# A change to a kernel

A Trainium2 kernel in raw Bass. Each change is traced through the code before it is run; then its result is given, and at the end why.

## The inputs

From the reference program:

~~~python
D_MODEL = 1024
BATCH = 1
SEQ = 256
DEPTH = 2
MEM_LEN = 256
EPS = 1e-6
SB_HEADS = 8
SB_HEAD_DIM = 64
SB_WIDTH = SB_HEADS * SB_HEAD_DIM
SB_BLOCK = 128
GLA_HEADS = 4
GLA_DK = 64
GLA_DV = 128
GLA_KW = GLA_HEADS * GLA_DK
GLA_VW = GLA_HEADS * GLA_DV
GLA_GATE_RANK = 16
GLA_GATE_TAU = 16.0
GLA_CHUNK = 64
CA_HEADS = 4
CA_HEAD_DIM = 128
CA_WIDTH = CA_HEADS * CA_HEAD_DIM
N_BRANCH = 3
IN_SPLITS = (SB_WIDTH, SB_WIDTH, SB_WIDTH, GLA_KW, GLA_KW, GLA_VW, GLA_GATE_RANK, GLA_VW, CA_WIDTH, N_BRANCH * D_MODEL)
IN_WIDTH = 3 * SB_WIDTH + 2 * GLA_KW + 2 * GLA_VW + GLA_GATE_RANK + CA_WIDTH + N_BRANCH * D_MODEL
D_FF = 2816
N_EXPERTS = 8
TOP_K = 2
D_FF_EXPERT = 3584
N_DENSE = (DEPTH + 1) // 2
N_MOE = DEPTH // 2
kernel_name = 'hybrid_sb_gla_memxattn_moe_trunk'
_drawn_inputs = setup_inputs
def setup_inputs(seed: int = 0) -> dict:
    key = jax.random.key(seed)
    ks = jax.random.split(key, 24)
    f32 = jnp.float32
    L = DEPTH
    def nrm(k, shape, fan_in):
        return jax.random.normal(k, shape, f32) * (fan_in ** -0.5)
    def gain(k, shape):
        return 1.0 + 0.1 * jax.random.normal(k, shape, f32)
    return {
        'x': jax.random.normal(ks[0], (BATCH, SEQ, D_MODEL), f32),
        'mem': jax.random.normal(ks[1], (BATCH, MEM_LEN, D_MODEL), f32),
        'mix_norm_g': gain(ks[2], (L, D_MODEL)),
        'w_in': nrm(ks[3], (L, D_MODEL, IN_WIDTH), D_MODEL),
        'sb_q_g': gain(ks[4], (L, SB_HEAD_DIM)),
        'sb_k_g': gain(ks[5], (L, SB_HEAD_DIM)),
        'gla_a_up': nrm(ks[6], (L, GLA_GATE_RANK, GLA_KW), GLA_GATE_RANK),
        'gla_a_b': 0.1 * jax.random.normal(ks[7], (L, GLA_KW), f32),
        'gla_o_g': gain(ks[8], (L, GLA_DV)),
        'ca_q_g': gain(ks[9], (L, CA_HEAD_DIM)),
        'ca_k_g': gain(ks[10], (L, CA_HEAD_DIM)),
        'mem_norm_g': gain(ks[11], (L, D_MODEL)),
        'w_mem_kv': nrm(ks[12], (L, D_MODEL, 2 * CA_WIDTH), D_MODEL),
        'w_br_sb': nrm(ks[13], (L, SB_WIDTH, D_MODEL), SB_WIDTH),
        'w_br_gla': nrm(ks[14], (L, GLA_VW, D_MODEL), GLA_VW),
        'w_br_ca': nrm(ks[15], (L, CA_WIDTH, D_MODEL), CA_WIDTH),
        'w_out': nrm(ks[16], (L, D_MODEL, D_MODEL), D_MODEL),
        'ffn_norm_g': gain(ks[17], (L, D_MODEL)),
        'ff_w_gate_up': nrm(ks[18], (N_DENSE, D_MODEL, 2 * D_FF), D_MODEL),
        'ff_w_down': nrm(ks[19], (N_DENSE, D_FF, D_MODEL), D_FF),
        'moe_w_router': nrm(ks[20], (N_MOE, D_MODEL, N_EXPERTS), D_MODEL),
        'moe_w_gate_up': nrm(ks[21], (N_MOE, N_EXPERTS, D_MODEL, 2 * D_FF_EXPERT), D_MODEL),
        'moe_w_down': nrm(ks[22], (N_MOE, N_EXPERTS, D_FF_EXPERT, D_MODEL), D_FF_EXPERT),
    }
def setup_inputs(seed=0):
    import zlib
    import numpy as np
    out = dict(_drawn_inputs(seed))
    spreads = {}
    factors = {'ca_q_g': 2.844}
    for name, (base, spread) in spreads.items():
        noise = np.random.default_rng([zlib.crc32(name.encode()), seed]).standard_normal(out[name].shape)
        drawn = base * np.exp(spread * noise) if base else spread * noise
        out[name] = __import__('jax').numpy.asarray(drawn.astype(out[name].dtype))
    for name, factor in factors.items():
        out[name] = (out[name] * factor).astype(out[name].dtype)
    return out
~~~

## The kernel

This version passes the check below. Parts that the changes do not touch are left out, as marked.

~~~python
from contextlib import ExitStack
import concourse.bass as bass
from concourse import mybir
F32 = mybir.dt.float32
F32R = mybir.dt.float32r
I32 = mybir.dt.int32
U32 = mybir.dt.uint32
ALU = mybir.AluOpType
ACT = mybir.ActivationFunctionType
AX = mybir.AxisListType
P = 128
SEQ, DM, MEM = 256, 1024, 256
NT = SEQ // P
# ... lines 14 to 16 left out
BW = 512
SB_HEADS, SB_DH = 8, 64
GLA_HEADS, GLA_DK, GLA_DV, GLA_CHUNK, GATE_RANK, GATE_TAU = 4, 64, 128, 64, 16, 16.0
CA_HEADS, CA_DH = 4, 128
# ... lines 21 to 33 left out
EXP_RAW, LOAD = 21, 3
# ... lines 35 to 38 left out
FF_BLOCKS = [(c, min(BW, D_FF - c)) for c in range(0, D_FF, BW)]
FF_PARTS = [FF_BLOCKS[:3], FF_BLOCKS[3:]]
FF_KT = 3 * BW // P
STEP = [(c, min(DM, D_EXP - c)) for c in range(0, D_EXP, DM)]
STEPS = len(STEP)
GU = [KT * 2 * w // EXP_SLAB for _, w in STEP]
DN = [w // P * DM // EXP_SLAB for _, w in STEP]
EXP_SLABS = sum(GU) + sum(DN)
SINGLE_SLOTS = 2
SINGLE = SINGLE_SLOTS * EXP_SLABS
# ... lines 49 to 54 stand in the diff
TURN = (EXP_RAW - SINGLE) % FIRST_RAW
def blocks_of(i):
    return BLOCKS_AT[i] if type(i) is int and i < len(BLOCKS_AT) else FEW_BLOCKS
def column(n):
    return slice(n, n + 1) if type(n) is int else bass.ds(n, 1)
def is_first(i):
    return type(i) is int and i == 0
WIDE_BLOCKS, FEW_BLOCKS = 3, 2
CAP, FEW = WIDE_BLOCKS * LANE, FEW_BLOCKS * LANE
BLOCKS_AT = (3, 2, 3, 2, 3, 3, 2)
FEW_SLOTS = EXPERTS - BLOCKS_AT.count(WIDE_BLOCKS)
RANK_OF_SLOT = (0, 1, 5, 2, 6, 7, 3, 4)
OVER = 6
# ... lines 68 to 86 left out
def product_table(w_in, w_mem_kv, w_br, w_out, ff_gu, ff_down):
    table = []
    def add(name, layer, kind, lhs, slabs, width, banks, taker):
        p = Product(name, layer, kind, lhs, slabs, width, banks, taker)
        p.first = sum(len(q.slabs) for q in table)
        p.end = p.first + len(slabs)
        p.before = [q for q in table if q.banks & banks][-3:]
# ... lines 94 to 98 left out
    def cols(name, layer, w, c, width, lhs, taker, pair=None):
# ... lines 100 to 108 left out
        add(name, layer, "cols", lhs, slabs, width, pairs[pair], taker)
    def rows(name, layer, w, r, n, lhs, banks):
        slabs = [w[r + P * k:r + P * (k + 1), :] for k in range(n)]
        add(name, layer, "rows", lhs, slabs, DM, banks, "rows")
    for l in range(LAYERS):
        cols("mem_k", l, w_mem_kv[l], 0, BW, "xt0", "act")
        for name, c in (("sb_q", C_SBQ), ("sb_k", C_SBK), ("sb_v", C_SBV)):
            cols(name, l, w_in[l], c, BW, "xt1", "act")
        cols("mem_v", l, w_mem_kv[l], BW, BW, "xt0", "act")
        for name, c, width in (("gla_qk", C_GQK, BW), ("ca_q", C_CAQ, BW), ("gla_v", C_GV, BW),
                               ("gla_a", C_GA, GATE_RANK), ("gla_r", C_GR, BW)):
            cols(name, l, w_in[l], c, width, "xt1", "act")
# ... lines 121 to 125 left out
        if l == 0:
            for part in FF_PARTS:
                for c, width in part:
                    cols("ff_gate", l, ff_gu, c, width, "xt0", "act", 0)
                    cols("ff_up", l, ff_gu, D_FF + c, width, "xt0", "dve", 1)
                rows("ff_down", l, ff_down, part[0][0], sum(x[1] for x in part) // P, "ht", four)
    [p for p in table if p.name == "ff_gate"][0].set_groups([GROUP], {0})
    return table
def trunk(nc, x_in, mem_in, mix_norm_g, w_in, sb_q_g, sb_k_g, gla_a_up, gla_a_b, gla_o_g, ca_q_g,
# ... lines 135 to 143 left out
    with ExitStack() as ctx:
        def sb(name, shape, dt=F32):
            return ctx.enter_context(nc.sbuf_tensor(name, shape, dt))
        def sem(name):
            return ctx.enter_context(nc.semaphore(name))
        xs = sb("xs", [P, NT, DM])
        head_gains = sb("head_gains", [P, LAYERS, 5])
        ms = sb("ms", [P, 8])
        rstd = sb("rstd", [P, 8])
        hms, hrs = sb("hms", [P, 16]), sb("hrs", [P, 16])
        half = sb("half", [P, 16])
        nms, nrstd = sb("nms", [P, NT]), sb("nrstd", [P, NT])
        mem_rstd = sb("mem_rstd", [P, NT])
        ident = sb("ident", [P, P])
        neg_tri = sb("neg_tri", [P, P])
        neg_one = sb("neg_one", [P, P])
        rev_tri = sb("rev_tri", [P, P])
        slot_i = sb("slot_i", [1, 1 + EXPERTS + OVER], I32)
        topu = sb("topu", [P, NT, EXPERTS], U32)
        route_w = sb("route_w", [P, KT, EXPERTS])
        route_g = sb("route_g", [P, KT])
        hn = sb("hn", [P, NT, DM])
        with ExitStack() as trunk_only:
            def early(name, shape, dt=F32):
                return trunk_only.enter_context(nc.sbuf_tensor(name, shape, dt))
            qT = early("qT", [P, 4, SEQ])
            kT = early("kT", [P, 4, SEQ])
# ... lines 171 to 176 left out
            cqT = early("cqT", [P, CA_HEADS, SEQ])
# ... lines 178 to 186 left out
            xt0 = early("xt0", [P, 2, KT, SEQ], F32R)
            tri = early("tri", [P, 2, P], F32R)
            a_up = early("a_up", [BIAS + 1, LAYERS, GLA_HEADS * GLA_DK])
            gaT = early("gaT", [BIAS + 1, SEQ])
            cum_tri = early("cum_tri", [P, P])
        exp_raw = sb("exp_raw", [P, EXP_RAW, EXP_SLAB])
        yf = sb("yf", [P, 2, WIDE_BLOCKS * OUT], F32R)
        hs = sb("hs", [P, WIDE_BLOCKS * STEP[0][1] // LANES])
# ... lines 195 to 201 stand in the diff
        route_s = hf[:, 1, 512:768].rearrange("p (t c) -> p t c", t=NT)
        route_pick = small[:, 0:EXPERTS]
        exp_slots = [exp_raw[:, n, :] for n in range(EXP_RAW)] + [exp_extra[:, :]]
        route_x = exp_raw[:, 19, :].rearrange("p (t k c) -> p t k c", t=NT, k=KT)
# ... lines 206 to 208 left out
        ht = r1[:, 0:2 * FF_KT * SEQ].rearrange("p (s k t) -> p s k t", s=2, k=FF_KT)
# ... lines 210 to 222 left out
        ecT, einvT = view(1024, 2, SEQ), view(1536, 2, SEQ)
        erev, kend = view(2048, NT, 256), view(2560, NT, 256)
        qdT, kiT = view(3072, 2, SEQ), view(3584, 2, SEQ)
# ... lines 226 to 229 left out
        pT = view(2048, NT, CA_HEADS, SEQ)
        utri, ones = neg_tri, neg_one
        iota_c = rev_tri
        def sm(a, *dims):
# ... lines 234 to 236 left out
            v = small[:, a:a + n]
# ... lines 238 to 240 left out
        picks = small[:, 32:64].rearrange("p (c t e) -> p c t e", c=2, t=NT)
# ... lines 242 to 246 left out
        count, key, rank, cap, few = (sm(240 + 8 * i, E) for i in range(5))
        base = sm(288, OVER)
        pos, comb = sm(296, NT, E), sm(312, NT, E)
        ahead_of = sm(328, E, E)
# ... lines 251 to 257 stand in the diff
        raw_ready = [sem(f"raw_ready{i}") for i in range(RAW)]
        hi_ready, lo_ready, slab_used = sem("hi_ready"), sem("lo_ready"), sem("slab_used")
        taken = {"act": sem("act_took"), "dve": sem("dve_took"), "rows": sem("tile_took")}
        tile_done, left_done = sem("tile_done"), sem("left_done")
        side_ready, side_free = sem("side_ready"), sem("side_free")
# ... lines 263 to 307 left out
        def place(i, j):
            n = i * EXP_SLABS + j if type(i) is int else SINGLE
            return PLACES[(n + TURN) % FIRST_RAW if n < SINGLE else j % EXP_RAW]
# ... lines 311 to 321 left out
        def token_column(i, b):
            if is_first(i):
                return (b + 1) * BW
            return DM + (BW if type(i) is int and i == 1 else 0) + b * OUT
        def banks_before(i):
            known = min(i, len(BLOCKS_AT)) if type(i) is int else len(BLOCKS_AT)
            return sum(len(token_banks(n, b)) for n, b in enumerate(BLOCKS_AT[:known])) + (i - known)
        def lanes_wide(s):
            return STEP[s][1] // LANES
        def hidden_chunks(s):
            return lanes_wide(s) // LANE
        def gate_up(s, h, blocks):
            w = lanes_wide(s)
            return pa[:, 0:blocks * BW].rearrange("p (b c) -> p b c", c=BW)[:, :, h * w:(h + 1) * w]
# ... lines 336 to 341 stand in the diff
            return w_raw[:, j % RAW, :]
        def by_rows(a):
            return a.rearrange("p (k c) -> p k c", k=KT)
        def stacked(s):
# ... lines 346 to 351 left out
        def in_order(side_work, product, alone):
# ... lines 353 to 364 left out
            for p in table:
# ... lines 366 to 371 left out
                elif p.name in ("branch0", "branch1", "branch2"):
                    finish({"branch0": "sb", "branch1": "gla", "branch2": "ca"}[p.name])
# ... lines 374 to 384 left out
        def side_names(p):
            return {"mem_k": ["head"], "sb_q": ["head"], "sb_k": ["head"], "ca_q": ["head"],
                    "sb_v": ["sb"], "gla_r": ["gla", "ca"], "ff_up": ["ff"]}.get(p.name, [])
        NORMED = ("mem_k", "sb_q", "sb_k", "ca_q")
        def split_slabs(p, splits_until, side, take, edge):
            for g, group in enumerate(p.groups):
                s = p.first + group[0] + 1 + AHEAD
                splits_until(s)
                if g not in p.by_tile:
                    side()
                    continue
                if g == 0:
                    edge("first")
# ... lines 398 to 443 left out
        def hidden_tile(p):
            c = [q for q in table if q.name == "ff_up"].index(p)
            part = [x for x in FF_PARTS if FF_BLOCKS[c] in x][0]
            return (FF_BLOCKS[c][0] - part[0][0]) // P
        @block.sync
        def _(sp):
# ... lines 450 to 504 left out
            def expert_slabs(e, i):
                end = EXP_SLABS if type(i) is int else END
                for j in range(0, end, LOAD):
                    sp.wait_ge(slab_used, i * EXP_SLABS + (PRE + j + LOAD - EXP_RAW))
                    n, at = j % EXP_RAW, place(i, j)
# ... lines 510 to 518 left out
            first = first_slabs()
            for s, src in enumerate(flat):
                if s == 2:
                    sp.dma_start(xs[:, :, :], tokens).then_inc(x_loaded, 16)
# ... lines 523 to 550 left out
            for t in range(NT):
                sp.wait_ge(added, slots * NT + (t + 1))
                sp.dma_start(result[:, t, :], xs[:, t, :]).then_inc(stored, 16)
            sp.wait_ge(stored, NT * 16)
        @block.gpsimd
        def _(pool):
            steps = 0
            def link(ins):
                nonlocal steps
                steps += 1
                ins.then_inc(pool_step, 1)
                pool.wait_ge(pool_step, steps)
# ... lines 563 to 652 left out
            def sb_work(l):
                for c in range(SB_HEADS // 2):
                    k = 4 * l + c
                    pool.wait_ge(sb_uu, k + 1)
                    link(pool.affine_select(out=sb_u[:, :, 0:P], in_=sb_u[:, :, 0:P],
                                            compare_op=ALU.is_gt, fill=0.0, base=0,
                                            pattern=[[0, 2], [1, P]], channel_multiplier=-1))
                    pool.affine_select(out=sb_u[:, :, SEQ:SEQ + P], in_=sb_u[:, :, SEQ:SEQ + P],
                                       compare_op=ALU.is_gt, fill=0.0, base=0,
                                       pattern=[[0, 2], [1, P]], channel_multiplier=-1)\
# ... lines 663 to 668 left out
                    link(pool.affine_select(out=sb_w[:, :, 0:P], in_=sb_w[:, :, 0:P],
                                            compare_op=ALU.is_gt, fill=0.0, base=0,
                                            pattern=[[0, 2], [1, P]], channel_multiplier=-1))
                    pool.affine_select(out=sb_w[:, :, SEQ:SEQ + P], in_=sb_w[:, :, SEQ:SEQ + P],
                                       compare_op=ALU.is_gt, fill=0.0, base=0,
                                       pattern=[[0, 2], [1, P]], channel_multiplier=-1)\
# ... lines 675 to 679 left out
            def gla_work(l):
# ... lines 681 to 689 left out
                pool.affine_select(out=scT, in_=scT, compare_op=ALU.is_ge, fill=0.0, base=0,
                                   pattern=[[0, 8], [1, P]], channel_multiplier=-1)\
# ... lines 692 to 706 left out
            def side_work(p):
                l = p.layer
                for name in side_names(p):
                    yield name, (head_work() if name == "head" else sb_work(l) if name == "sb"
# ... lines 711 to 717 left out
            link(pool.tensor_tensor(route_pick, ident[:, 0:E], ident[:, LANE:LANE + E], ALU.add))
            for g in range(2, LANES):
                link(pool.tensor_tensor(route_pick, route_pick, ident[:, g * LANE:g * LANE + E],
                                        ALU.add))
            pool.tensor_tensor(route_pad[:, :, 0:E], route_w[:, :, :],
                               route_g[:, :].unsqueeze(2).broadcast_to([P, KT, E]), ALU.mult)\
                .then_inc(route_folded, 1)
            link(pool.memset(ones[:, :], 1.0))
            link(pool.memset(utri[:, :], 1.0))
            link(pool.affine_select(out=utri[:, :], in_=utri[:, :], compare_op=ALU.is_gt, fill=0.0,
                                    base=0, pattern=[[1, P]], channel_multiplier=-1))
# ... lines 729 to 735 stand in the diff
            link(pool.iota(order, pattern=[[1, OVER]], base=1, channel_multiplier=0,
                           allow_small_or_imprecise_dtypes=True))
            pool.iota(iota_e, pattern=[[1, E]], base=0, channel_multiplier=0,
                      allow_small_or_imprecise_dtypes=True).then_inc(r_const, 1)
            inverse_root()
        @block.scalar
        def _(act):
            steps = 0
            def link(ins):
                nonlocal steps
                steps += 1
                ins.then_inc(act_step, 1)
                act.wait_ge(act_step, steps)
# ... lines 749 to 769 left out
            def square(src, t, last=False):
                if last and t == 0:
                    act.wait_ge(turn_lo, turns)
                elif last:
                    act.wait_ge(route_act, 1)
                    act.wait_ge(route_dve, 1)
                dump = ps[:, (1 - t) * DM:(2 - t) * DM] if last else gates[:, t, :]
# ... lines 777 to 838 left out
            def bank(p, t):
# ... lines 840 to 843 left out
            def product(p, side, finish):
# ... lines 845 to 867 left out
                if p.name == "gla_a":
                    at = min(p.banks) * BW
# ... lines 870 to 901 left out
            def sb_work(l):
                for c in range(SB_HEADS // 2):
# ... lines 904 to 926 left out
                    act.activation(ot[0][:, 0, c, :], ps[:, 0:SEQ], ACT.Copy).then_inc(sb_hi, 1)
# ... lines 928 to 1032 left out
            def expert(i, blocks, blocks_ago, blocks_next):
# ... lines 1034 to 1036 left out
                for s in range(STEPS):
                    used += GU[s]
                    act.wait_ge(slab_used, used)
                    if s > 0 or not is_first(i):
                        act.wait_ge(e_turned, i * STEPS + s)
# ... lines 1042 to 1055 left out
        def _(dve):
            steps = 0
            def link(ins):
                nonlocal steps
                steps += 1
                ins.then_inc(dve_step, 1)
                dve.wait_ge(dve_step, steps)
# ... lines 1063 to 1082 left out
            def mean_square(t):
                dve.wait_ge(norm_sq, norms + t + 1)
                dve.tensor_scalar(nms[:, t:t + 1], nms[:, t:t + 1], 1.0 / DM, EPS, ALU.mult,
                                  ALU.add).then_inc(norm_ms, 1)
# ... lines 1087 to 1179 left out
            def take(p, t):
# ... lines 1181 to 1187 left out
                if last_out(p) and t == NT - 1:
                    dve.wait_ge(left_done, 1)
                    dve.tensor_tensor(xs[:, t, LEFT], pa[:, t * DM:t * DM + BW],
                                      xs[:, t, LEFT], ALU.add).then_inc(route_sum, 1)
# ... lines 1192 to 1196 left out
                    dve.tensor_tensor(xs[:, t, RIGHT], pa[:, t * DM + BW:(t + 1) * DM],
                                      xs[:, t, RIGHT], ALU.add).then_inc(route_sum, 1)
# ... lines 1199 to 1202 left out
                if p.name == "out" and t == NT - 1:
# ... lines 1204 to 1206 left out
                    dve.tensor_tensor(xs[:, t, RIGHT], pa[:, t * DM + BW:(t + 1) * DM],
                                      xs[:, t, RIGHT], ALU.add).then_inc(taken["rows"], 1)
# ... lines 1209 to 1253 left out
            def mean_squares(n, dh, ms):
# ... lines 1255 to 1261 left out
                dve.tensor_scalar(ms[:, 0:NT * n], ms[:, 0:NT * n], 1.0 / dh, EPS, ALU.mult,
                                  ALU.add).then_inc(head_ms, 1)
# ... lines 1264 to 1291 left out
            def sb_work(l):
                for c in range(SB_HEADS // 2):
# ... lines 1294 to 1297 left out
                    dve.scalar_tensor_tensor(out=sb_u, in0=z, scalar=0.0, in1=sb_e, op0=ALU.max,
                                             op1=ALU.add).then_inc(sb_uu, 1)
# ... lines 1300 to 1320 left out
            def gla_work(l):
# ... lines 1322 to 1336 left out
                for t in range(NT):
                    v = ps[:, t * BW:(t + 1) * BW].rearrange("p (a b t) -> p a b t", a=2, b=2)
                    cols = slice(t * P, (t + 1) * P)
# ... lines 1340 to 1347 left out
                for c in range(3):
# ... lines 1349 to 1353 left out
                    last = (c + 1) * GLA_CHUNK - 1
# ... lines 1355 to 1375 left out
                dve.tensor_tensor(go, go, gr[:, :, :], ALU.mult).then_inc(gla_scaled, 1)
# ... lines 1377 to 1380 left out
                for t in range(NT):
                    cols = slice(t * P, (t + 1) * P)
# ... lines 1383 to 1391 left out
            def ca_work(l):
# ... lines 1393 to 1405 left out
                dve.tensor_tensor(probs, probs, rstd[:, 0:n].unsqueeze(2).broadcast_to([P, n, MEM]),
                                  ALU.mult).then_inc(ca_scaled, 1)
# ... lines 1408 to 1427 left out
            def ff_work(width, k0):
# ... lines 1429 to 1432 left out
                for t in range(NT):
                    cols = slice(t * P, (t + 1) * P)
# ... lines 1435 to 1466 left out
            dve.tensor_tensor(assign, pick1, pick2, ALU.add).then_inc(r_assign, 1)
# ... lines 1468 to 1478 left out
            def turn_tokens(i, blocks):
                for n, part in enumerate(token_banks(i, blocks)):
                    at, w = token_column(i, part[0]), len(part) * OUT
# ... lines 1482 to 1487 left out
            dve.tensor_tensor(wd, wd, nrstd[:, :], ALU.mult).then_inc(r_gap, 1)
            def slot_tables():
# ... lines 1490 to 1492 left out
                link(dve.scalar_tensor_tensor(out=key, in0=count, scalar=float(E), in1=iota_e,
                                              op0=ALU.mult, op1=ALU.add))
# ... lines 1495 to 1498 left out
                link(dve.tensor_reduce(rank, ahead_of, AX.X, ALU.add))
                link(dve.tensor_scalar(few, rank, 1.0, None, ALU.is_ge))
                link(dve.scalar_tensor_tensor(out=few, in0=rank, scalar=float(FEW_SLOTS), in1=few,
                                              op0=ALU.is_le, op1=ALU.mult))
                link(dve.tensor_scalar(cap, few, float(FEW - CAP), float(CAP), ALU.mult, ALU.add))
                link(dve.tensor_tensor(excess, count, cap, ALU.subtract))
                link(dve.tensor_scalar(over, excess, 0.0, None, ALU.is_gt))
                for n in range(1, -(-(SEQ - FEW) // FEW)):
                    link(dve.scalar_tensor_tensor(out=over, in0=excess, scalar=float(n * FEW),
                                                  in1=over, op0=ALU.is_gt, op1=ALU.add))
                link(dve.tensor_tensor_scan(oidx, over, ozero, 0.0, ALU.add, ALU.add))
                link(dve.tensor_scalar(slotf[:, 0:1], oidx[:, E - 1:E], float(E), None, ALU.add))
# ... lines 1511 to 1519 left out
                link(dve.tensor_tensor(spare, spare, mtmp[:, 0:OVER, :], ALU.mult))
                link(dve.tensor_tensor(mtmp, mk, iota_e.unsqueeze(1).broadcast_to(every_slot),
                                       ALU.mult))
                link(dve.tensor_reduce(slotf[:, 1:1 + SLOTS], mtmp, AX.X, ALU.add))
                dve.tensor_copy(slot_i[0:1, :], slotf[0:1, :]).then_inc(r_table, 1)
                dve.wait_ge(r_wd, 1)
                link(dve.tensor_scalar(w1, wd, 1.0, None, ALU.add))
                link(dve.reciprocal(w1, w1))
                link(dve.tensor_tensor(w2, w1, wd, ALU.mult))
                link(dve.tensor_tensor(pick1, pick1, w1.unsqueeze(2).broadcast_to([P, NT, E]),
                                       ALU.mult))
                link(dve.tensor_tensor(pick2, pick2, w2.unsqueeze(2).broadcast_to([P, NT, E]),
                                       ALU.mult))
                link(dve.tensor_tensor(comb, pick1, pick2, ALU.add))
                link(dve.tensor_scalar(start_at, before, 1.0, float(-FEW), ALU.add, ALU.mult))
                link(dve.tensor_tensor(start_at, start_at, cap, ALU.add))
                link(dve.tensor_tensor(mtmp[:, 0:OVER, :], spare,
                                       start_at.unsqueeze(1).broadcast_to(three), ALU.mult))
                link(dve.tensor_reduce(base, mtmp[:, 0:OVER, :], AX.X, ALU.add))
                link(dve.scalar_tensor_tensor(out=base, in0=order, scalar=float(FEW), in1=base,
                                              op0=ALU.mult, op1=ALU.add))
                for t in range(NT):
                    link(dve.tensor_tensor(mtmp, mk, pos[:, t:t + 1, :].broadcast_to(every_slot),
                                           ALU.mult))
                    link(dve.tensor_reduce(slot_pos[:, t, 0:SLOTS], mtmp, AX.X, ALU.add))
                    link(dve.tensor_tensor(slot_pos[:, t, E:SLOTS], slot_pos[:, t, E:SLOTS], base,
                                           ALU.subtract))
                    link(dve.tensor_tensor(mtmp, mk, comb[:, t:t + 1, :].broadcast_to(every_slot),
                                           ALU.mult))
                    link(dve.tensor_reduce(slot_comb[:, t, 1:1 + SLOTS], mtmp, AX.X, ALU.add))
                name_positions(0)
                dve.wait_ge(pos_ready, 1)
                name_tokens(1)
            def name_tokens(i):
                for t in range(NT):
                    dve.tensor_scalar(sel[:, t, :], iota_c[:, 0:CAP], slot_pos[:, t, column(i)],
                                      None, ALU.is_equal).then_inc(sel_ready, 1)
# ... lines 1557 to 1574 stand in the diff
                name_positions(i + 1)
                if not is_first(i):
                    name_tokens(i + 1)
            def output_lo(n, blocks):
                dve.wait_ge(y_hi, n)
                dve.tensor_tensor(yf[:, 1, 0:blocks * OUT], ps[:, 0:blocks * OUT],
                                  yf[:, 0, 0:blocks * OUT].bitcast(F32), ALU.subtract)\
                    .then_inc(y_ready, 1)
            def expert(i, blocks, blocks_ago, blocks_next):
# ... lines 1584 to 1586 left out
                for s in range(STEPS):
# ... lines 1588 to 1591 left out
                    dve.wait_ge(e_silu, i * STEPS + (s + 1))
                    dve.tensor_tensor(hidden_rows(s, blocks), gate_up(s, 1, blocks),
                                      hidden_rows(s, blocks), ALU.mult).then_inc(e_h, 1)
                    dve.wait_ge(e_h, i * STEPS + (s + 1))
                    n = blocks * lanes_wide(s)
                    dve.transpose(hf[:, s % 2, 0:n], hs[:, 0:n]).then_inc(e_turned, 1)
# ... lines 1598 to 1605 left out
            slots = dve.value_load(slot_i[0:1, 0:1], min_val=EXPERTS, max_val=SLOTS)
            for i in range(1, len(BLOCKS_AT)):
                expert(i, blocks_of(i), blocks_of(i - 1), blocks_of(i + 1))
            with dve.Fori(len(BLOCKS_AT), slots) as i:
# ... lines 1610 to 1620 stand in the diff
            frees = 0
            def enter():
                nonlocal frees
                if frees:
# ... lines 1625 to 1628 left out
            def turn_tokens(normed, banks, t, first=False):
# ... lines 1630 to 1635 left out
                src = start_x[t] if first else hn[:, t, :]
# ... lines 1637 to 1641 left out
            def idle_turns(n, bank):
                for _ in range(n):
                    pe.matmul(pa[:, bank * BW:bank * BW + P], ident[:, :], ident[:, :], start=True,
# ... lines 1645 to 1709 left out
            def product(p, side, finish):
# ... lines 1711 to 1730 left out
                def multiply(n, tiles):
# ... lines 1732 to 1743 left out
                    for kk in range(per):
                        k = n * per + kk
                        for t in tiles:
                            hi, lo = (lhs[:, h, k, t * P:(t + 1) * P] for h in range(2))
                            for c in range(0, p.width, BW):
                                w = min(BW, p.width - c)
                                at = kk * p.width + c
# ... lines 1751 to 1757 left out
                def multiply_halves(group, t):
                    for c in range(2):
                        for i, n in enumerate(group):
                            s = p.first + n
                            hi, lo = (lhs[:, h, n, t * P:(t + 1) * P] for h in range(2))
                            at = slice(c * BW, (c + 1) * BW)
# ... lines 1764 to 1774 left out
                for g, group in enumerate(p.groups):
# ... lines 1776 to 1781 left out
                    for t in range(NT):
# ... lines 1783 to 1789 left out
                        for i, n in enumerate(group):
                            ins = multiply(n, [t])
                            last = n == group[-1]
# ... lines 1793 to 1824 left out
            def mm(dst, a, b, start, stop):
                return pe.matmul(dst, a, b, start=start, stop=stop, skip_group_check=True)
# ... lines 1827 to 1865 left out
            def gla_work(l):
# ... lines 1867 to 1895 left out
                for b in range(2):
                    for t in range(NT):
                        for h in range(2):
                            r = slice(h * GLA_DK, (h + 1) * GLA_DK)
                            cols = slice(t * P, (t + 1) * P)
                            at = (2 + h) * BW + (b * NT + t) * P
                            mm(ps[:, at:at + P], kiT[r, b, cols], qdT[r, b, cols],
                               b == 0 and t == 0, True)
                for c in range(3):
                    t, r = c // 2, slice((c % 2) * GLA_CHUNK, (c % 2 + 1) * GLA_CHUNK)
                    for b in range(2):
                        for h in range(2):
                            head = 2 * b + h
                            at = (c % 2) * BW + (c // 2) * 256 + b * GLA_DV
# ... lines 1910 to 1919 left out
                for b in range(2):
                    for t in range(NT):
                        for h in range(2):
                            head, at = 2 * b + h, h * BW + (b * NT + t) * P
                            mm(ps[:, at:at + P], scT[:, h * 4 + b * NT + t, :],
                               gv[:, t, head * GLA_DV:(head + 1) * GLA_DV], b == 0 and t == 0, False)
                for b in range(2):
                    for c in range(1, 4):
                        for h in range(2):
                            r = slice(h * GLA_DK, (h + 1) * GLA_DK)
                            o = slice((c % 2) * GLA_CHUNK, (c % 2 + 1) * GLA_CHUNK)
                            at = h * BW + (b * NT + c // 2) * P
# ... lines 1932 to 1946 left out
            def ca_work(l):
# ... lines 1948 to 1950 left out
                for t in range(NT):
                    for h in range(CA_HEADS):
                        at = (t * CA_HEADS + h) * MEM
# ... lines 1954 to 1963 left out
                for m in range(NT):
                    for t in range(NT):
                        for h in range(CA_HEADS):
                            at = m * 2 * BW + h * SEQ + t * P
# ... lines 1968 to 1976 left out
                for h in range(CA_HEADS):
                    for m in range(NT):
                        ins = mm(ps[:, h * SEQ:(h + 1) * SEQ], cv[:, m, h * CA_DH:(h + 1) * CA_DH],
# ... lines 1980 to 1993 left out
            def side_work(p):
                l = p.layer
                for name in side_names(p):
                    yield name, (head_work() if name == "head" else sb_work(l) if name == "sb"
# ... lines 1998 to 2017 left out
            mm(pa[:, BW:BW + NT * E], utri[:, :], assign.rearrange("p t e -> p (t e)"), True, False)
            mm(pa[:, BW + E:BW + 2 * E], ones[:, :], assign[:, 0, :], False, True)\
                .then_inc(route_pos, 1)
            mm(pa[:, 3 * BW:3 * BW + E], ones[:, :], assign[:, 0, :], True, False)
            mm(pa[:, 3 * BW:3 * BW + E], ones[:, :], assign[:, 1, :], False, True)\
                .then_inc(route_count, 1)
            idle_passes(1, 2)
            def gather(n, blocks):
                ends = [part[-1] for part in token_banks(n, blocks)]
                for b in range(blocks):
                    at = token_column(n, b)
                    for t in range(NT):
                        if b == 0:
                            pe.wait_ge(sel_ready, n * NT + (t + 1))
                        for g in range(LANES):
                            ins = mm(lane(ps, g)[:, at:at + OUT],
                                     sel[:, t, b * LANE:(b + 1) * LANE],
                                     hn[:, t, g * OUT:(g + 1) * OUT],
                                     at % BW == 0 and t == 0, t == NT - 1)
                    if b in ends:
                        ins.then_inc(gathered, 1)
            gather(0, blocks_of(0))
            def scatter_slot(n, blocks):
# ... lines 2041 to 2063 stand in the diff
                    pe.wait_ge(added, i * NT + NT)
                pe.wait_ge(pos_ready, i + 1)
                for t in range(NT):
                    ins = mm(ps[:, DM + t * P:DM + (t + 1) * P],
                             pos_now[:, t:t + 1].broadcast_to([P, P]), ident[:, :], t == 0, True)
                ins.then_inc(selt_turned, 1)
            def expert(i, blocks, blocks_ago, blocks_next):
                j = 0
                def gate_and_up(s, part):
                    nonlocal j
                    w = 2 * lanes_wide(s)
                    n = KT // GU[s]
                    banks = token_banks(i, blocks)
                    for q in part:
                        wait_slab(pe, i, j)
                        for kk in range(n):
                            k = q * n + kk
                            for b in range(blocks):
                                for m, bank in enumerate(banks):
                                    if s == 0 and k == 0 and b == bank[0]:
                                        pe.wait_ge(x_ready, banks_before(i) + (m + 1))
                                for g in range(LANES):
                                    c = kk * LANES * w + g * w
                                    ins = mm(lane(pa, g)[:, b * BW:b * BW + w],
                                             xf[:, (b * KT + k) * LANE:(b * KT + k + 1) * LANE],
                                             exp_slots[place(i, j)][:, c:c + w],
                                             k == 0, k == KT - 1)
                        ins.then_inc(slab_used, 1)
                        j += 1
                def down(s, part):
                    nonlocal j
                    pe.wait_ge(e_turned, i * STEPS + (s + 1))
                    chunks = hidden_chunks(s)
                    n = EXP_SLAB // DM
                    for q in part:
# ... lines 2099 to 2113 stand in the diff
                if is_first(i):
                    turn_choice(i)
                    gather(1, blocks_next)
                else:
                    scatter_slot(i, blocks_ago)
                pe.wait_ge(e_h, i * STEPS + 1)
# ... lines 2120 to 2124 left out
                for s in range(2, STEPS):
                    if s == STEPS - 1 and not is_first(i):
                        pe.wait_ge(selt_ready, i + 1)
                        gather(i + 1, blocks_next)
                    pe.wait_ge(e_h, i * STEPS + s)
                    gate_and_up(s, range(GU[s]))
                    if s < STEPS - 1:
                        down(s - 1, range(DN[s - 1]))
                down(STEPS - 2, range(DN[STEPS - 2]))
                down(STEPS - 1, range(DN[STEPS - 1]))
# ... lines 2135 to 2139 left out
            with pe.Fori(len(BLOCKS_AT), slots) as i:
                expert(i, FEW_BLOCKS, FEW_BLOCKS, FEW_BLOCKS)
# ... lines 2142 to 2144 left out
            for t, bank in enumerate((ps, pa)):
                scatter_last(t, bank).then_inc(tail_scattered, 1)
# ... lines 2147 to 2149 left out
def expert_slabs_in_order(gate_up, down):
# ... lines 2151 to 2159 left out
    def gate_and_up(s):
        c, w = STEP[s]
        both = gate_up.reshape(EXPERTS, LANES, KT, LANE, 2, D_EXP)[:, :, :, :, :, c:c + w]
        both = both.transpose(0, 2, 1, 3, 4, 5)
        both = both.reshape(EXPERTS, KT, P, 2, LANES, w // LANES).transpose(0, 1, 2, 4, 3, 5)
        put(both.reshape(EXPERTS, KT, P, 2 * w))
    def rows_of_down(s):
        c, w = STEP[s]
        rows = down[:, c:c + w].reshape(EXPERTS, LANES, w // P, LANE, DM)
        put(rows.transpose(0, 2, 1, 3, 4).reshape(EXPERTS, w // P, P, DM))
    for s in range(STEPS):
# ... lines 2171 to 2173 left out
    rows_of_down(STEPS - 1)
# ... lines 2175 to 2195 left out
~~~

## The check

Each version is built for the chip and then run in the instruction-level simulator with its race detector on. The run must end, and the outputs must be finite and agree with the reference within bounds. A version can fail by a data race, a semaphore race, a deadlock, NaN or inf, wrong values, a read of memory that it has not written, or a refusal by the build. The simulator fills memory that was never written with NaN and refuses most reads of bytes that still belong to an earlier tile.

## Change 1, to the kernel above

~~~diff
--- before.py
+++ after.py
@@ -49,6 +49,7 @@
 END = EXP_SLABS - 2 * LOAD
 HT = DM // P
 LANE, LANES = 32, 4
+PAIR, HALVES = 2 * LANE, 2
 OUT = DM // LANES
 HT_END = STEP[-1][1] // P
 assert EXP_SLABS % EXP_RAW == 0 and EXP_RAW % LOAD == 0
@@ -195,7 +196,7 @@
         xf = sb("xf", [P, WIDE_BLOCKS * OUT])
         hf = sb("hf", [P, 2, WIDE_BLOCKS * STEP[0][1] // LANES])
         sel = sb("sel", [P, NT, CAP])
-        selT = sb("selT", [P, WIDE_BLOCKS, SEQ], F32R)
+        selT = sb("selT", [P, 2, SEQ], F32R)
         small = sb("small", [P, 768])
         exp_extra = sb("exp_extra", [P, EXP_SLAB])
         route_pad = hf[:, 1, 256:512].rearrange("p (k c) -> p k c", c=LANE)
@@ -251,7 +252,7 @@
         slot_pos, slot_comb = sm(400, NT, SLOTS + 1), sm(432, NT, SLOTS + 1)
         before, excess, start_at = sm(464, E), sm(472, E), sm(480, E)
         mk, mtmp = sm(496, SLOTS, E), sm(608, SLOTS, E)
-        pos_now, row_no = small[:, 744:744 + NT], small[:, 748:748 + WIDE_BLOCKS]
+        pos_now, row_no = small[:, 744:744 + NT], small[:, 748:750]
         iota_e, rank_of_slot, order = sm(720, E), sm(728, E), sm(736, OVER)
         pa = ctx.enter_context(nc.psum_tensor("pa", [P, 4 * BW], F32))
         ps = ctx.enter_context(nc.psum_tensor("ps", [P, 4 * BW], F32))
@@ -336,6 +337,8 @@
         def hidden_rows(s, blocks):
             w = lanes_wide(s)
             return hs[:, 0:blocks * w].rearrange("p (b c) -> p b c", c=w)
+        def half_rows(a, h):
+            return a[h * PAIR:(h + 1) * PAIR]
         def lane(a, g):
             return a[g * LANE:(g + 1) * LANE]
         def raw_slot(j):
@@ -729,7 +732,8 @@
             link(pool.iota(iota_c[:, :], pattern=[[1, P]], base=1, channel_multiplier=0,
                            allow_small_or_imprecise_dtypes=True))
             for g in range(LANES):
-                link(pool.iota(lane(row_no, g), pattern=[[LANE, WIDE_BLOCKS]], base=1,
+                link(pool.iota(lane(row_no, g), pattern=[[PAIR - g % 2 * LANE, 2]],
+                               base=1 + g % 2 * LANE,
                                channel_multiplier=1, allow_small_or_imprecise_dtypes=True))
             for n, r in enumerate(RANK_OF_SLOT):
                 link(pool.memset(rank_of_slot[:, n:n + 1], float(r)))
@@ -1557,18 +1561,16 @@
             def name_positions(i):
                 dve.tensor_copy(pos_now.unsqueeze(2), slot_pos[:, :, column(i)])\
                     .then_inc(pos_ready, 1)
-            by_lane = ps[:, :].rearrange("p (g t c) -> p g t c", g=LANES, t=NT)
-            xs_lane = xs[:, :, :].rearrange("p t (g c) -> p t g c", g=LANES)
             def add_slot(i):
                 dve.wait_ge(scattered, i)
                 for t in range(NT):
-                    dve.scalar_tensor_tensor(out=xs_lane[:, t], in0=by_lane[:, :, t, :],
+                    dve.scalar_tensor_tensor(out=xs[:, t, :], in0=ps[:, t * DM:(t + 1) * DM],
                                              scalar=slot_comb[:, t, column(i)],
-                                             in1=xs_lane[:, t], op0=ALU.mult, op1=ALU.add)\
+                                             in1=xs[:, t, :], op0=ALU.mult, op1=ALU.add)\
                         .then_inc(added, 1)
             def choose(i, blocks):
                 dve.wait_ge(selt_turned, i + 1)
-                for b in range(blocks):
+                for b in range(blocks - 1):
                     ins = dve.tensor_scalar(selT[:, b, :], ps[:, DM:DM + SEQ], row_no[:, b:b + 1],
                                             None, ALU.is_equal)
                 ins.then_inc(selt_ready, 1)
@@ -1610,11 +1612,9 @@
                 expert(i, FEW_BLOCKS, FEW_BLOCKS, FEW_BLOCKS)
             for t, bank in enumerate((ps, pa)):
                 dve.wait_ge(tail_scattered, t + 1)
-                dve.scalar_tensor_tensor(out=xs_lane[:, t],
-                                         in0=bank[:, :].rearrange("p (g c) -> p g c", g=LANES)
-                                         [:, :, 0:OUT],
+                dve.scalar_tensor_tensor(out=xs[:, t, :], in0=bank[:, 0:DM],
                                          scalar=slot_comb[:, t, column(slots)],
-                                         in1=xs_lane[:, t], op0=ALU.mult, op1=ALU.add)\
+                                         in1=xs[:, t, :], op0=ALU.mult, op1=ALU.add)\
                     .then_inc(added, 1)
         @block.tensor
         def _(pe):
@@ -2041,23 +2041,26 @@
                 pe.wait_ge(selt_ready, n)
                 pe.wait_ge(y_ready, n)
                 for t in range(NT):
-                    for b in range(blocks):
-                        for part in range(2):
-                            for g in range(LANES):
-                                c = g * BW + t * OUT
-                                ins = mm(ps[:, c:c + OUT],
-                                         lane(selT, g)[:, b, t * P:(t + 1) * P],
-                                         lane(yf, g)[:, part, b * OUT:(b + 1) * OUT],
-                                         b == 0 and part == 0 and t == 0,
-                                         b == blocks - 1 and part == 1)
+                    cols = slice(t * P, (t + 1) * P)
+                    for part in range(2):
+                        for h in range(HALVES):
+                            ins = mm(ps[:, t * DM + h * BW:t * DM + (h + 1) * BW],
+                                     half_rows(selT, h)[:, 0, cols],
+                                     half_rows(yf, h)[:, part, 0:BW], part == 0,
+                                     part == 1 and blocks == 2)
+                    if blocks == 2:
+                        continue
+                    for part in range(2):
+                        for g in range(LANES):
+                            c = t * DM + g * OUT
+                            ins = mm(ps[:, c:c + OUT], lane(selT, g)[:, 1, cols],
+                                     lane(yf, g)[:, part, BW:BW + OUT], False, part == 1)
                 ins.then_inc(scattered, 1)
             def scatter_last(t, bank):
-                for b in range(FEW_BLOCKS):
-                    for g in range(LANES):
-                        ins = mm(bank[:, g * BW:g * BW + OUT],
-                                 lane(selT, g)[:, b, t * P:(t + 1) * P].bitcast(F32),
-                                 lane(hs, g)[:, b * OUT:(b + 1) * OUT], b == 0,
-                                 b == FEW_BLOCKS - 1)
+                for h in range(HALVES):
+                    ins = mm(bank[:, h * BW:(h + 1) * BW],
+                             half_rows(selT, h)[:, 0, t * P:(t + 1) * P].bitcast(F32),
+                             half_rows(hs, h)[:, 0:BW], True, True)
                 return ins
             def turn_choice(i):
                 if not is_first(i):
@@ -2099,15 +2102,19 @@
                         wait_slab(pe, i, j)
                         for kk in range(n):
                             k = q * n + kk
-                            for b in range(blocks):
-                                for g in range(LANES):
-                                    c = kk * DM + g * OUT
-                                    ins = mm(lane(ps, g)[:, b * OUT:(b + 1) * OUT],
-                                             hf[:, s % 2, (b * chunks + k) * LANE:
-                                                (b * chunks + k + 1) * LANE],
-                                             exp_slots[place(i, j)][:, c:c + OUT],
-                                             s == 0 and k == 0 and b * OUT % BW == 0,
-                                             s == STEPS - 1 and k == HT_END - 1)
+                            first, last = s == 0 and k == 0, s == STEPS - 1 and k == HT_END - 1
+                            hidden = hf[:, s % 2, 0:blocks * chunks * LANE]\
+                                .rearrange("p (b k c) -> p b k c", b=blocks, k=chunks)[:, :, k, :]
+                            for h in range(HALVES):
+                                c = kk * DM + h * BW
+                                ins = mm(half_rows(ps, h)[:, 0:BW], hidden[:, 0:2, :],
+                                         exp_slots[place(i, j)][:, c:c + BW], first, last)
+                            if blocks == 2:
+                                continue
+                            for g in range(LANES):
+                                c = kk * DM + g * OUT
+                                ins = mm(lane(ps, g)[:, BW:BW + OUT], hidden[:, 2, :],
+                                         exp_slots[place(i, j)][:, c:c + OUT], first, last)
                         ins.then_inc(slab_used, 1)
                         j += 1
                 gate_and_up(0, range(GU[0]))
~~~

### Trace

1. The hunks, in order.
- Constants: `PAIR, HALVES = 64, 2`.
- `selT` shrinks from 3 to 2 planes of `[P, SEQ]` F32R.
- `row_no` shrinks from 3 to 2 columns, `small[:, 748:750]`.
- `half_rows(a, h)`: partitions 64h to 64h+63.
- GpSimd iota for `row_no`, with parity-dependent step and base.
- DVE `add_slot`: reads `ps[:, t*DM:(t+1)*DM]` instead of `by_lane`. `choose` makes `blocks - 1` planes.
- DVE tail: reads `bank[:, 0:DM]`.
- PE `scatter_slot` and `scatter_last`: 64-row operands at new PSUM columns, plus 32-row operands for a third block.
- PE `down`: 64-column-tile outputs in `ps[:, 0:BW]`, with the third block in `ps[:, BW:BW+OUT]`.
- No semaphore changes its count.

2. `row_no`. With LANE = 32, even g gives step 64 and base 1: row r holds 1+r and 65+r. Odd g gives step 32 and base 33: row r holds 33+r and 65+r. Column 0 is therefore 1..64 down each half, and column 1 is 65..96 down each lane. The channel term is counted from the lane's first partition, as the removed iota also needed. Two pattern entries fill exactly two columns. The writes stay linked on GpSimd as before. Closed.

3. `choose`. Does every caller leave `ins` defined? Blocks are 3 or 2, so the trips are b = 0, 1 or b = 0. Plane 0 selects positions 1..64 and plane 1 selects 65..96. Two planes suffice, and one `selt_ready` increment per slot remains. Closed.

4. `down`, operand. `hf[:, s % 2, 0:blocks*chunks*32]` viewed as (b k c) at k gives column (b*chunks + k)*32 + c, the old address. For s = 0, w = 1024, so `lanes_wide` is 256 and chunks is 8. In the last step w = 512, so chunks is 4 and `HT_END` is 4. `hidden[:, 0:2, :]` is `[128, 2, 32]`: 64 stationary columns for 64 output partitions, the two 32-column runs separated by chunks*32 elements. Partitions stay in dim 0. Whether the builder takes this two-dimensional stationary operand is not settled by printed lines; nothing printed forbids it.

5. `down`, output. For h = 0, c = kk*1024 and output goes to partitions 0..63 of bank 0. For h = 1, c = kk*1024+512 and output goes to partitions 64..127 of bank 0. N = 512 fp32 is exactly one bank, the stated matmul maximum. Row 64h + 32b + r now holds token r of block b at output columns h*512 onward. The third block goes to lane g, columns 512..767, in bank 1, as before.

6. Accumulation bits in `down`. Could the second start clear the first half's sums? The Trainium skill's PSUM page says the start flag clears the bits of one bank over the quadrants written. h = 0 owns quadrants 0 and 1, h = 1 owns 2 and 3. In bank 1 each lane owns one quadrant. Only s == 0 and k == 0 starts. All groups are distinct, so this closes. These matmuls use 128 rows and differ only in column tile.

7. Into `yf`. `output_lo` subtracts column for column over `ps[:, 0:blocks*OUT]`, preserving partitions. The high copy's lines are left out, but the columns occupied are still 0..512 or 0..768. Each `yf` half thus has 64 token rows in columns 0..511, matching `selT` plane 0. Its third region has 32 rows per lane, matching plane 1.

8. `scatter_slot`, two blocks. t = 0: h = 0 writes ps 0:512 (bank 0), and h = 1 writes 512:1024 (bank 1). t = 1: banks 2 and 3. Part 0 starts and part 1 adds. K = 64 on partitions 0..63 or 64..127, M = 128. Each 64-row tile has its own bank, so the two row tiles never meet in one. The result is output column h*512 + c of token block t, exactly what `ps[:, t*DM:(t+1)*DM]` means in `add_slot`. Closed.

9. `scatter_slot`, three blocks, as when slot 1 scatters slot 0 (`BLOCKS_AT[0]` is 3). After the halves, for t = 0 and part = 0, `c = t * DM + g * OUT`:
- g = 0: rows 0..31, ps columns 0..255, bank 0.
- g = 1: rows 32..63, columns 256..511, bank 0.
- g = 2: rows 64..95, columns 512..767, bank 1.
- g = 3: rows 96..127, columns 768..1023, bank 1.
t = 1 repeats this with banks 2 and 3. Values: the columns had their bits set by the halves with start, and the False start adds. The arithmetic is right.

10. Are g = 0 and g = 1 ordered with respect to each other? They read disjoint row groups of the array, and nothing stands between them: no wait and no other instruction. M = 128, so both write all four quadrants of bank 0. The PSUM page states that different row tiles may not access the same bank at the same time, that software must order them, and that two such writes of one tiling mode into one bank and quadrant raise `PSUM_COLLISION` from 4 fp32 columns upward. The tensor-engine page gives start offsets of about 4 ns for matmuls in distinct row groups, so completion in program order does not keep their writes apart. Disjoint columns do not help, since the collision is per bank and quadrant.

11. Was this also true before? The removed line was `c = g * BW + t * OUT`: lane g had bank g alone. The removed `scatter_last` also used `g * BW`, one bank per row tile. In `gla_work`, 64-row operands likewise go to `(2 + h) * BW`, `(c % 2) * BW` and `h * BW`. The changed three-block path drops that separation. It is reached with certainty, because slot 0 has three blocks in the static schedule.

12. Remaining waits. `add_slot` at t = 0 reads banks 0 and 1 after `scattered`. `turn_choice` waits `added` for both t before writing bank 2. The scatter still covers all four banks, as before, behind `selt_ready` and `y_ready`. The lines between `e_h` and `range(2, STEPS)` are left out. `down` writes no column it did not write before.

13. Tail. `scatter_last` uses plane 0 and `hs` columns 0..511, K = 64, with bank h for half h and single-shot start and stop. DVE reads `bank[:, 0:DM]`, two banks, both written, with one PSUM input. Closed. Each row tile has its own bank here.

14. Weighing. Layout, positions, bits and counts all agree, so wrong values are unlikely. The one rule broken is in step 10: row tiles 0 and 1 (and 2 and 3) write one PSUM bank with nothing ordering them, first met in the scatter of slot 0. The doubt is whether the simulator's detector models collisions between two matmuls of one queue; if it does not, the arithmetic passes. The forecast is a PSUM bank conflict, reported as a data race.

Verdict before the run: it fails with a data race (chance of passing: 38 in 100).

### Result

The version was refused by the build.

~~~text
AssertionError: matmul: the stationary operand (lhsT) lowers to [[1536, 128], [256, 2], [1, 32]], which must be a [K, M] pattern with exactly one free dimension (got 3 dims including the partition dim); slice or rearrange lhsT so its free dims merge (the compiler back end: "RHS AP can only have one free dimension")
  line 2142, in _: expert(0, blocks_of(0), 0, blocks_of(1))
  line 2131, in expert: down(0, range(DN[0]))
  line 2110, in down: ins = mm(half_rows(ps, h)[:, 0:BW], hidden[:, 0:2, :],
  line 1826, in mm: return pe.matmul(dst, a, b, start=start, stop=stop, skip_group_check=True)
~~~

## Trying a fix

Step 4 of the trace left this operand open. In its `[[1536, 128], [256, 2], [1, 32]]`, 1536 is the row of `hf`, 256 is `chunks * LANE` at step 0, and `[256, 2]` is the two blocks of `hidden[:, 0:2, :]`, which cannot merge. Separate block slices leave one free dimension.

~~~diff
--- before.py
+++ after.py
@@ -2108,6 +2108,7 @@
                             for h in range(HALVES):
                                 c = kk * DM + h * BW
-                                ins = mm(half_rows(ps, h)[:, 0:BW], hidden[:, 0:2, :],
-                                         exp_slots[place(i, j)][:, c:c + BW], first, last)
+                                for b in range(2):
+                                    ins = mm(lane(ps, h * 2 + b)[:, 0:BW], hidden[:, b, :],
+                                             exp_slots[place(i, j)][:, c:c + BW], first, last)
                             if blocks == 2:
                                 continue
~~~

Each stationary operand becomes 32 adjacent columns, and lane `2h + b` starts at partition 64h + 32b, so the paired layout read by `half_rows(yf, h)` is unchanged. Each start clears only its own quadrant of bank 0, and the slab counts stay. The refusal should go. The main risk is the conflict of step 10: in the three-block scatter, lanes 0 and 1, then 2 and 3, share a PSUM bank, which the refusal hid from the check. Chance of passing: 66 in 100.

The patched version failed with a data race.

~~~text
PsumBankConflict: PSUM bank conflict (core 0): PE WRITE(ps) and the earlier PE WRITE(ps) both use PSUM bank 4, partitions 0-31, and nothing orders them: the earlier instruction is PE instruction #4117 and engine PE is only synchronized with PE instructions through #4048. PSUM collision: two Tensor Engine matmuls from different row tiles (stationary operands at SBUF partitions 0 and 32, tiling mode 32x128) write the same PSUM bank quadrant (partitions 0-127 and 0-127) without ordering. The PE array runs different row tiles of one tiling mode concurrently; on trn2 this is NRT error 1004 (PSUM_COLLISION) at 4 or more fp32 columns per matmul and silently wrong sums at 1-2 columns. Order the two with a semaphore wait, or put them on different banks. (neuron-cc's scheduler fences such pairs, in a pass concourse does not run; Tile serializes the accesses to each PSUM bank.)
[cut]
~~~

### A second try, on top of the first

The first fault is gone: `down` builds, and a second fault that the refusal hid shows, the one of step 10. In the cut message, #4117 is the earlier PE write, #4048 is how far PE is synchronized with itself, and 0 and 32 are the start partitions of lanes 0 and 1. The third block's `c = t * DM + g * OUT` puts both in the first bank of `ps`, named bank 4. The same slip holds for lanes 2 and 3, and for t = 1. `add_slot` fixes the columns, so the row tile must change instead: 64-row operands, already one half per bank. Both lanes of a half hold block-three tokens, so one lane's selection must be zero: plane 1 serves even lanes, plane 2 odd ones. That needs a third `selT` plane and `row_no` column. Waits between lanes would need added increments.

~~~diff
--- before.py
+++ after.py
@@ -197,5 +197,5 @@
         hf = sb("hf", [P, 2, WIDE_BLOCKS * STEP[0][1] // LANES])
         sel = sb("sel", [P, NT, CAP])
-        selT = sb("selT", [P, 2, SEQ], F32R)
+        selT = sb("selT", [P, 3, SEQ], F32R)
         small = sb("small", [P, 768])
         exp_extra = sb("exp_extra", [P, EXP_SLAB])
@@ -253,5 +253,5 @@
         before, excess, start_at = sm(464, E), sm(472, E), sm(480, E)
         mk, mtmp = sm(496, SLOTS, E), sm(608, SLOTS, E)
-        pos_now, row_no = small[:, 744:744 + NT], small[:, 748:750]
+        pos_now, row_no = small[:, 744:744 + NT], small[:, 748:751]
         iota_e, rank_of_slot, order = sm(720, E), sm(728, E), sm(736, OVER)
         pa = ctx.enter_context(nc.psum_tensor("pa", [P, 4 * BW], F32))
@@ -732,8 +732,9 @@
             link(pool.iota(iota_c[:, :], pattern=[[1, P]], base=1, channel_multiplier=0,
                            allow_small_or_imprecise_dtypes=True))
+            link(pool.memset(row_no, 0.5))
             for g in range(LANES):
-                link(pool.iota(lane(row_no, g), pattern=[[PAIR - g % 2 * LANE, 2]],
-                               base=1 + g % 2 * LANE,
-                               channel_multiplier=1, allow_small_or_imprecise_dtypes=True))
+                for n, start in ((0, 1 + g % 2 * LANE), (1 + g % 2, 1 + PAIR)):
+                    link(pool.iota(lane(row_no, g)[:, n:n + 1], pattern=[[1, 1]], base=start,
+                                   channel_multiplier=1, allow_small_or_imprecise_dtypes=True))
             for n, r in enumerate(RANK_OF_SLOT):
                 link(pool.memset(rank_of_slot[:, n:n + 1], float(r)))
@@ -1571,5 +1572,5 @@
             def choose(i, blocks):
                 dve.wait_ge(selt_turned, i + 1)
-                for b in range(blocks - 1):
+                for b in range(2 * blocks - 3):
                     ins = dve.tensor_scalar(selT[:, b, :], ps[:, DM:DM + SEQ], row_no[:, b:b + 1],
                                             None, ALU.is_equal)
@@ -2054,6 +2055,8 @@
                         for g in range(LANES):
                             c = t * DM + g * OUT
-                            ins = mm(ps[:, c:c + OUT], lane(selT, g)[:, 1, cols],
-                                     lane(yf, g)[:, part, BW:BW + OUT], False, part == 1)
+                            ins = mm(ps[:, c:c + OUT],
+                                     half_rows(selT, g // 2)[:, 1 + g % 2, cols],
+                                     half_rows(yf, g // 2)[:, part, BW:BW + OUT], False,
+                                     part == 1)
                 ins.then_inc(scattered, 1)
             def scatter_last(t, bank):
~~~

Half 0 now writes only the first bank of each t, and half 1 only the second, so no two row tiles share a bank. The value 0.5 equals no whole position, so the unwanted lane adds zero times a finite number. `choose` makes three planes for three blocks and one for two. `selT` and `row_no` return to their old sizes, which fit. What remains is a left-out reader of these names or the single-column iota; both risks look small. Chance of passing: 84 in 100.

The patched version passed the check.

The runs bear out both faults: the operand builds, then the row tiles no longer share a bank. The patched version was not run on a chip. It cures both, but gives up the 64-column pairs in `down` and the smaller `selT` and `row_no`. "the row tile must change instead" is too strong: `add_slot` is itself part of the change, so a bank per lane was open too. Waits or an explicit drain between lanes were not tested.

## Why change 1 failed

The rule comes from the build's message: the stationary operand of a matmul may have exactly one free dimension. The removed loop kept it by passing one run of 32 columns per block.

The second fault, hidden by the refusal, falls under the rule of the Trainium skill's PSUM page: different row tiles of one tiling mode may not write one bank and quadrant unordered. The removed scatter kept to it with one bank per lane.

On a chip. The build refuses this version, so no program exists and nothing reaches a chip.

The trace in hindsight. Step 4 went wrong. It worked out "the two 32-column runs separated by chunks*32 elements", the pattern that the build refuses, then passed on with "nothing printed forbids it". The absence of a printed rule is not a permission, and step 14 dropped the doubt: its "The one rule broken is in step 10" was false. In `down` the change put a stationary operand of two separated runs in place of single runs, a reason to rank a refusal first.

Steps 9 to 11 hold. The run of the first patch reported the conflict of step 10 for lanes 0 and 1, and it also settled the doubt of step 14: the detector does follow two matmuls of one queue. The build is met before any race, so the ranking failed, not the finding.

To carry over. When a change merges several matmuls into one wider one, write out the stationary operand as [step, count] pairs and check that its free dimensions merge into one; blocks left apart by an inner index do not. Then list the row tiles that write each PSUM bank, since a refusal by the build can hide a conflict there.
